# A change to a kernel

A Trainium2 kernel in raw Bass. Each change is traced through the code before it is run; then its result is given, and at the end why.

## The inputs

From the reference program:

~~~python
D_MODEL = 1024
BATCH = 1
SEQ = 256
DEPTH = 2
GRID_W = 64
CTX_LEN = 256
N_MIXERS = 2
N_ATTN_LAYERS = (DEPTH + N_MIXERS - 1) // N_MIXERS
N_LRU_LAYERS = DEPTH // N_MIXERS
HEAD_DIM = 64
N_HEADS = D_MODEL // HEAD_DIM
N_KV_HEADS = 4
GQA_GROUP = N_HEADS // N_KV_HEADS
WINDOW = 128
BLOCK = 128
ROPE_BASE = 10000.0
D_RNN = 1280
LRU_BLOCK_W = 256
N_LRU_BLOCKS = D_RNN // LRU_BLOCK_W
CONV_W = 4
CONV_LEFT = 2
LRU_C = 8.0
D_FF = 4 * D_MODEL
N_MOD = 6
EPS = 1e-6
NEG_INF = -1e30
DEPTH_2 = 1
N_Q_HEADS = 8
N_KV_HEADS_2 = 2
GQA_GROUP_2 = N_Q_HEADS // N_KV_HEADS_2
ATTN_W = N_Q_HEADS * HEAD_DIM
KV_W = N_KV_HEADS_2 * HEAD_DIM
Q_BLOCK = 128
ROPE_THETA = 10000.0
SSD_HEAD_DIM = 64
SSD_HEADS = 8
SSD_W = SSD_HEADS * SSD_HEAD_DIM
SSD_GROUPS = 2
HEADS_PER_GROUP = SSD_HEADS // SSD_GROUPS
D_STATE = 64
D_CONV = 7
CONV_CH = SSD_W + 2 * SSD_GROUPS * D_STATE
CHUNK = 128
SPLIT_SIZES = (ATTN_W, KV_W, KV_W, SSD_W, CONV_CH, 2 * SSD_HEADS, 2 * D_MODEL)
N_EXPERT_GROUPS = 4
def setup_inputs(seed=0):
    out = dict(first_inputs(seed))
    for name, value in second_inputs(seed + 1).items():
        if name != "x":
            out[name + "_2"] = value
    return out
def setup_inputs(seed=0):
    import zlib
    import numpy as np
    out = dict(_drawn_inputs(seed))
    spreads = {}
    factors = {'attn_sink': 8.0,
     'lru_conv_b': 2.769,
     'lru_b_a': 47.172,
     'lru_b_i': 23.423,
     'b_gate_2': 2.882,
     'q_norm_w_2': 8.0,
     'k_norm_w_2': 7.913,
     'conv_b_2': 3.245,
     'ssd_norm_w_2': 3.311,
     'b_router_group_2': 8.0,
     'b_router_expert_2': 20.876,
     'norm_ffn_w_2': 3.922}
    for name, (base, spread) in spreads.items():
        noise = np.random.default_rng([zlib.crc32(name.encode()), seed]).standard_normal(out[name].shape)
        drawn = base * np.exp(spread * noise) if base else spread * noise
        out[name] = __import__('jax').numpy.asarray(drawn.astype(out[name].dtype))
    for name, factor in factors.items():
        out[name] = (out[name] * factor).astype(out[name].dtype)
    return out
~~~

## The kernel

This version passes the check below. Parts that the changes do not touch are left out, as marked.

~~~python
import math
from contextlib import ExitStack
import numpy as np
import concourse.bass as bass
from concourse import mybir
from concourse.alu_op_type import AluOpType as ALU
ACT = mybir.ActivationFunctionType
F32 = mybir.dt.float32
F32R = mybir.dt.float32r
BF16 = mybir.dt.bfloat16
I32 = mybir.dt.int32
AX = mybir.AxisListType
ds = bass.ds
P = 128
# ... lines 15 to 21 left out
UNIT = 1024
NSTAGE = 4
NRING = 8
RNN = 1280
RB = 5
NEXP = 16
FE = 512
USED = "unit_used"
class Affine:
    def __init__(self, base, per=0, trips=1):
        self.base, self.per, self.trips = base, per, trips
    def at(self, lane):
        if self.per == 0:
            return self.base
        if lane.i is None:
            return self.base + self.per * (self.trips - 1)
        assert self.base > 0, "a wait on a register must stay positive"
        return lane.i * self.per + self.base
class Plan:
    def __init__(self, sem, psum):
        self.sem, self.psum = sem, psum
# ... lines 43 to 50 left out
class Lane:
    def __init__(self, eng, name, plan):
        self.eng, self.name, self.plan, self.sem = eng, name, plan, plan.sem
# ... lines 54 to 56 left out
        self.per, self.uper, self.unit_per, self.trips = {}, {}, 0, 1
        self.unit = 0
        self.ada = 0
    def at(self, name, value):
        v = value.at(self) if isinstance(value, Affine) else value
        assert not isinstance(v, int) or v > 0, (self.name, name, v)
        return self.sem(name), v
# ... lines 64 to 72 left out
    def take(self, key, b):
        k, per = self.plan.uses[b], self.uper.get(b, 0) if self.i is not None else 0
        self.plan.uses[b] += 1
        self.plan.entry[key] = {"b": b, "k": Affine(k + 1, per, self.trips)}
# ... lines 77 to 88 left out
    def loop(self, trips, per, units=0, banks=None):
        return _Loop(self, trips, per, units, banks or {})
class _Loop:
    def __init__(self, lane, trips, per, units, banks):
        self.lane, self.trips, self.per, self.units, self.banks = lane, trips, per, units, banks
    def __enter__(self):
        ln = self.lane
        self.start, self.unit0 = dict(ln.count), ln.unit
        self.uses0 = list(ln.plan.uses)
        self.cm = ln.eng.Fori(0, self.trips)
        ln.i = self.cm.__enter__()
        ln.per, ln.uper, ln.unit_per, ln.trips = self.per, self.banks, self.units, self.trips
        step = ln.name + "_step"
        if self.per.get(step):
            ln.last = (step, Affine(ln.count.get(step, 0), self.per[step]))
            ln.eng.wait_ge(*ln.own())
        else:
            ln.last = None
        return ln.i
    def __exit__(self, *a):
        if a[0]:
            return
        ln = self.lane
        self.cm.__exit__(*a)
        grown = {n: c - self.start.get(n, 0) for n, c in ln.count.items() if c != self.start.get(n, 0)}
        assert grown == self.per, (ln.name, "per trip", grown, "declared", self.per)
        for n, g in grown.items():
            ln.count[n] += g * (self.trips - 1)
        if self.banks:
            used = {b: ln.plan.uses[b] - self.uses0[b] for b in range(8) if ln.plan.uses[b] != self.uses0[b]}
            assert used == self.banks, (ln.name, "banks per trip", used, "declared", self.banks)
            for b, g in used.items():
                ln.plan.uses[b] += g * (self.trips - 1)
        assert ln.unit - self.unit0 == self.units, (ln.name, "units per trip", ln.unit - self.unit0)
        ln.unit += self.units * (self.trips - 1)
        ln.i, ln.per, ln.uper, ln.unit_per, ln.trips = None, {}, {}, 0, 1
        step = ln.name + "_step"
        ln.last = (step, Affine(ln.count.get(step, 0))) if ln.count.get(step) else None
def build(nc, x, c, ctx_in, c_ctx, ada_w, ada_b, norm_g, mlp_w1, mlp_w2, attn_w_qkv, attn_w_o, attn_sink,
# ... lines 128 to 132 left out
    with ExitStack() as stack:
# ... lines 134 to 138 left out
        def sem(name):
            if name not in sems:
                sems[name] = stack.enter_context(nc.semaphore(name))
            return sems[name]
        psum = [stack.enter_context(nc.psum_tensor(f"bank{b}", [P, 512], F32)) for b in range(8)]
        plan = Plan(sem, psum)
        stage = [sb(f"stage{s}", [P, UNIT]) for s in range(NSTAGE)]
        whi = [sb(f"weights_hi{s}", [P, UNIT], F32R) for s in range(NRING)]
        wlo = [sb(f"weights_lo{s}", [P, UNIT], F32R) for s in range(NRING)]
        XC = sb("x_and_ctx", [P, 4, D])
# ... lines 149 to 164 left out
        MC = sb("mod_cols", [P, 2, 6, KT, 2])
# ... lines 166 to 202 left out
        expert_stage = stage + [XC[:, 2, :], XC[:, 3, :], WORK[:, 10240:11264], WORK[:, 1024:2048]]
# ... lines 204 to 231 left out
        def gain(layer, r):
            return GM[:, layer * 32 + r * 8:layer * 32 + r * 8 + 8]
        def unit_of(kind, *args):
            if kind == "kn":
                w, k, n = args
                return (2, 512), w.rearrange("(k p) n -> p k n", p=P)[:, k:k + 2, n]
            if kind == "row":
                w, k = args
                return (1, 1024), w.rearrange("(k p) n -> p k n", p=P)[:, k:k + 1, :]
            if kind == "m":
                w, n = args
                return (KT, P), w.rearrange("(k p) n -> p k n", p=P)[:, :, n]
            if kind == "quad":
                w, k, n = args
                return (4, 256), w.rearrange("(k p) n -> p k n", p=P)[:, k:k + 4, n]
            if kind == "gate":
                w, n = args
                return (2, 2, 256), w[:, n].rearrange("a (k p) j -> p a k j", p=P)
        GATE_UNITS = [84 + 4 + 6 * n + 4 + j for n in range(RB - 1) for j in range(2)] + [84 + 4 + 24, 84 + 4 + 25]
# ... lines 251 to 253 left out
        def late(ln, u):
            return ln.i is None and TOTAL[0] and u >= first_expert_unit()
        def slot_of(ln, u):
            return (u - first_expert_unit()) % len(expert_stage) if late(ln, u) else u % NSTAGE
        def landing(ln, u):
            return expert_stage[slot_of(ln, u)] if late(ln, u) else stage[u % NSTAGE]
        def landings(u):
            return u // NSTAGE + 1 + sum(g <= u and g % NSTAGE == u % NSTAGE for g in GATE_UNITS)
        def ln_slice(start, size):
            return slice(start, start + size) if isinstance(start, int) else ds(start, size)
        def load_unit(sp, unit):
            u = sp.unit
            per = unit_step(sp)
            slot = slot_of(sp, u)
            if late(sp, u):
                before = u - len(expert_stage)
# ... lines 270 to 278 stand in the diff
                dst = dst.rearrange("p (a b) -> p a b", a=dims[0])
                sp.eng.dma_start(dst, src).then_inc(sem(f"stage{slot}_full"), 16)
            else:
                assert u in GATE_UNITS
                dst = dst.rearrange("p (a b c) -> p a b c", a=dims[0], b=dims[1])
                for a in range(2):
                    sp.eng.dma_start(dst[:, a], src[:, a]).then_inc(sem(f"stage{slot}_full"), 16)
            sp.unit += 1
        def unit_step(ln):
            return ln.unit_per if ln.i is not None else 0
        def landed(ln, u):
            per = unit_step(ln)
            if late(ln, u):
                first, slot = first_expert_unit(), slot_of(ln, u)
                already = landings(first - NSTAGE + slot) if slot < NSTAGE else 0
                return f"stage{slot}_full", 16 * (already + (u - first) // len(expert_stage) + 1)
            return f"stage{u % NSTAGE}_full", Affine(16 * landings(u), 16 * per // NSTAGE)
        CAP = {"act": 12, "dve": 12}
        def split_hi(act, n=1):
            for _ in range(n):
                u, per = act.unit, unit_step(act)
                if act.i is None and u >= CAP.get("act", TOTAL[0] - 12 * NEXP):
                    return
                if u >= NRING:
                    act.eng.wait_ge(*act.at(USED, Affine(u - NRING + 1, per)))
# ... lines 304 to 314 stand in the diff
                dve.eng.tensor_tensor(wlo[u % NRING][:], landing(dve, u)[:],
                                      whi[u % NRING][:].bitcast(F32), ALU.subtract).then_inc(sem("lo_ready"), 1)
# ... lines 317 to 323 stand in the diff
                v = t[u % NRING][:]
                views.append(v.rearrange("p (a b) -> p a b", a=shape[0]) if len(shape) == 2
                             else v.rearrange("p (a b c) -> p a b c", a=shape[0], b=shape[1]))
            return views
        def unit_end(pe, ins, key=None):
            ins.then_inc(sem(USED), 1)
            pe.last = (USED, Affine(pe.unit, unit_step(pe), pe.trips))
            if key is not None:
# ... lines 332 to 339 left out
        def norm_at(tag, what, n):
            return sem(f"norm_{what}"), n + (NORMS.index(tag) if what == "col" else 0)
        PAIRS, SINGLES = [(0, 1), (2, 3)], [(0,), (1,)]
        PARTS = {"n0b": PAIRS, "n1": PAIRS, "n1b": SINGLES, "n2": SINGLES, "n3": SINGLES}
# ... lines 344 to 346 left out
        def tile_at(tag, what, tt):
            names = list(PARTS)
            ahead = sum(len(PARTS[t]) * len(PARTS[t][0]) for t in names[:names.index(tag)])
            return sem(f"tile_{what}"), ahead + tt + 1
        def turned_at(tag, what, part, d):
            return sem(f"turned_{what}"), 16 * list(PARTS).index(tag) + KT * part + d + 1
# ... lines 353 to 374 left out
        def turn_act(act, tag, part, shift):
            cols, who = part_cols(tag, part), part if len(PARTS[tag][part]) == 2 else 0
            per = KT // len(TURN_BANKS[tag][part])
            for d in range(KT):
# ... lines 379 to 381 left out
                if not shift:
                    act.eng.activation(hhi[:, d, cols], ps, ACT.Copy,
                                       scale=colA[:, d, 0:1]).then_inc(*act.mark("turned_hi"))
                    continue
# ... lines 386 to 391 left out
        def turn_dve(dve, tag, part, shift):
            cols = part_cols(tag, part)
            per = KT // len(TURN_BANKS[tag][part])
            for d in range(KT):
                dve.eng.wait_ge(*turned_at(tag, "hi", part, d if shift else d - d % per + per - 1))
                if shift:
                    i = dve.eng.tensor_tensor(hlo[:, d, cols], tbuf[:, d % 2, cols], hhi[:, d, cols].bitcast(F32),
                                              ALU.subtract)
                else:
                    i = dve.eng.scalar_tensor_tensor(out=hlo[:, d, cols], in0=part_src(tag, part, d),
                                                     scalar=colA[:, d, 0:1], in1=hhi[:, d, cols].bitcast(F32),
                                                     op0=ALU.mult, op1=ALU.subtract)
# ... lines 404 to 474 left out
        def norm_dve2(dve, tag, tiles):
            width = 128 * len(tiles)
            for d in range(KT):
# ... lines 478 to 480 left out
                dve.eng.tensor_tensor(hlo[:, d, 0:width], tbuf[:, d % 2, 0:width],
                                      hhi[:, d, 0:width].bitcast(F32), ALU.subtract).then_inc(*dve.mark("norm_h"))
# ... lines 483 to 494 left out
        def ada_fills(p):
            return sum(ada_buf(j) == ada_buf(p) for j in range(p + 1) if (j < 8) == (p < 8))
# ... lines 497 to 500 left out
        def ring_before(p):
            pair = RING_PAIRS[ada_buf(p) - 6][1]
            return max(u for u in range(12) if u % NRING // 2 == pair) + 1
        def ada_load(g, first, end):
            for p in range(first, end):
                pair, k = p // 8, p % 8
                if ada_before(p) is not None:
                    g.wait_ge(sem("ada_used"), ada_before(p) + 1)
                elif ada_buf(p) >= 6:
                    g.wait_ge(sem(USED), ring_before(p))
# ... lines 511 to 544 left out
        def ada_dve(dve, pair):
            layer, m0 = pair // 3, 2 * (pair % 3)
# ... lines 547 to 550 left out
            for w in range(2):
                dst = MC[:, layer].rearrange("p m d w -> p w (m d)")[:, w, m0 * 8:m0 * 8 + 16]
# ... lines 553 to 577 left out
        def mlp_pe(pe, tag, ntt):
            T = ntt * P
            for what in MLP_ORDER:
# ... lines 581 to 590 left out
                else:
                    n, fp = int(what[1]), int(what[2])
                    wh, wl = unit_begin(pe, (2, 512))
                    for tt in range(ntt):
# ... lines 595 to 599 left out
                        for f in range(2):
                            if n == 0 and tt == 0:
                                pe.eng.wait_ge(*pe.at(tag + "_f", Affine(2 * fp + f + 1, 4)))
# ... lines 603 to 608 left out
        def mlp_act(act, tag, ntt, nsplit):
            T = ntt * P
            for m in range(4):
                act.eng.wait_ge(*act.filled((tag, "h", m)))
                ps = plan.bank((tag, "h", m))
                if m >= 2:
                    act.eng.wait_ge(*act.at(tag + "_f", Affine(m - 1, 4)))
# ... lines 616 to 620 left out
        def mlp_dve(dve, tag, ntt, Y, nsplit):
            T = ntt * P
            for m in range(4):
                dve.eng.wait_ge(*dve.at(tag + "_m", Affine(m + 1, 4)))
# ... lines 625 to 627 left out
                dve.eng.tensor_tensor(flo[:, m, 0:T], tbuf[:, m % 2, 0:T],
                                      fhi[:, m, 0:T].bitcast(F32), ALU.subtract).then_inc(*dve.mark(tag + "_f"))
                split_lo(dve, nsplit)
            for n in range(2):
                for tt in range(ntt):
# ... lines 633 to 635 left out
                    dst = Y[:, tt, n * 512:n * 512 + 512]
                    dve.eng.tensor_tensor(dst, dst, ps[:], ALU.add).then_inc(*dve.free(key))
# ... lines 638 to 640 left out
        def ff_at(group, what, n):
            names = list(FF)
            return sem(f"ff_{what}"), sum(FF[g] for g in names[:names.index(group)]) + n
        def release(pe, ins, u, key=None):
            ins.then_inc(sem(USED), 1)
            pe.last = (USED, Affine(u + 1))
            if key is not None:
                plan.entry[key]["full"] = pe.last
        def hidden_pe(pe, tag, part, m, views, cols, h_ready, last, unit):
# ... lines 650 to 658 left out
            if last:
                release(pe, mm, unit, (tag, part, m))
            else:
                mm.then_inc(*pe.fill((tag, part, m)))
        def hidden_act(act, group, idx, tag, part, m, cols):
            act.eng.wait_ge(*act.filled((tag, part, m)))
            if idx >= 2:
                act.eng.wait_ge(*ff_at(group, "lo", idx - 1))
# ... lines 667 to 669 left out
        def hidden_dve(dve, group, idx, m, cols):
            dve.eng.wait_ge(*ff_at(group, "hi", idx + 1))
# ... lines 672 to 674 left out
            dve.eng.tensor_tensor(flo[:, m, cols], tbuf[:, m % 2, cols], fhi[:, m, cols].bitcast(F32),
                                  ALU.subtract).then_inc(*dve.mark("ff_lo"))
        def mlp_first_y_pe(pe, tag, group, ntt):
            for n in range(2):
                for fp in range(2):
                    wh, wl = unit_begin(pe, (2, 512))
                    for tt in range(ntt):
                        key = (tag, "y", n, tt)
                        if fp == 0:
# ... lines 684 to 686 left out
                        for f in range(2):
                            half = 2 * tt // ntt
                            if n == 0 and 2 * tt % ntt == 0:
                                pe.eng.wait_ge(*ff_at(group, "lo", 4 * half + 2 * fp + f + 1))
                            tok = slice(tt * P, (tt + 1) * P)
                            mm = three(pe, psum[4 + tt][:], wh[:, f, :], wl[:, f, :], fhi[:, 2 * fp + f, tok],
                                       flo[:, 2 * fp + f, tok], fp == 0 and f == 0, fp == 1 and f == 1, False)
                        if fp == 1 and tt < ntt - 1:
                            mm.then_inc(*pe.fill(key))
                    unit_end(pe, mm, (tag, "y", n, ntt - 1) if fp == 1 else None)
# ... lines 697 to 704 left out
        def mlp_last_y_pe(pe, tag, group, tt, views, u0, f0, last):
            for n in range(2):
# ... lines 707 to 710 left out
                for fp in range(2):
                    if len(views) < 2 * n + fp + 1:
                        views.append(unit_begin(pe, (2, 512)))
                    wh, wl = views[2 * n + fp]
                    for f in range(2):
                        if n == 0:
                            pe.eng.wait_ge(*ff_at(group, "lo", f0 + 2 * fp + f + 1))
                        tok = slice(tt * P, (tt + 1) * P)
                        mm = three(pe, psum[bank][:], wh[:, f, :], wl[:, f, :], fhi[:, 2 * fp + f, tok],
                                   flo[:, 2 * fp + f, tok], fp == 0 and f == 0, fp == 1 and f == 1, False)
                    if last:
                        release(pe, mm, u0 + 2 * n + fp, (tag, "yl", n, tt) if fp else None)
                    elif fp:
                        mm.then_inc(*pe.fill((tag, "yl", n, tt)))
        def y_added_dve(dve, tag, tt, Y):
            for n in range(2):
                dve.eng.wait_ge(*dve.filled((tag, "yl", n, tt)))
                dst = Y[:, tt, n * 512:n * 512 + 512]
                i = dve.eng.tensor_tensor(dst, dst, plan.bank((tag, "yl", n, tt))[:], ALU.add)
# ... lines 730 to 734 left out
        def mlp_loop(ln, tag, ntt, trips, units, body):
            banks = {0: 2, 1: 1, 2: 1, **{4 + tt: 2 for tt in range(ntt)}}
            per = {"pe": {f"bank{4 + tt}_full": 2 for tt in range(ntt - 1)},
                   "act": {tag + "_m": 4}, "sp": {},
                   "dve": {"dve_step": 4, tag + "_f": 4}}[ln.name]
            with ln.loop(trips, per, units, banks if ln.name == "pe" else None) as i:
                body(i)
# ... lines 742 to 770 left out
        R, I, SUM, GT = work(0, 4, 512), work(2048, 4, 512), work(5120, 10, TX), work(7680, 10, TX)
# ... lines 772 to 807 left out
        def hidden_count(p):
            return sum(2 if dense(j) else 1 for j in range(p + 1))
        def dense_before(p):
            return sum(dense(j) for j in range(p))
# ... lines 812 to 830 left out
        def stream_sp(sp):
            for n in range(3):
                for kq in range(4):
                    load_unit(sp, unit_of("kn", attn_w_qkv[0], 2 * kq, slice(n * 512, n * 512 + 512)))
                    if n == 0 and kq == 3:
                        sp.eng.dma_start(rope[:].rearrange("p a b c -> p (a b c)"), rope_tables).then_inc(sem("tables"), 16)
                        sp.eng.dma_start(sink[:], attn_sink[0:1, :].to_broadcast([P, 16])).then_inc(sem("sinks"), 16)
            small_loads(sp.eng)
            for n in range(2):
                for kq in range(4):
                    if n == 1 and kq == 0:
                        ada_load(sp.eng, 8, 48)
                    load_unit(sp, unit_of("kn", attn_w_o[0], 2 * kq, slice(n * 512, n * 512 + 512)))
            def mlp_units(layer, group):
                for what in MLP_ORDER:
                    if what[0] == "h":
                        load_unit(sp, unit_of("m", mlp_w1[layer], ds(group * 512 + int(what[1]) * P, P)))
                    elif what[0] == "y":
                        n, fp = int(what[1]), int(what[2])
                        w = mlp_w2[layer].rearrange("(g k p) n -> p g k n", p=P, k=4)
                        load_unit(sp, ((2, 512), w[:, ds(group, 1), 2 * fp:2 * fp + 2, n * 512:n * 512 + 512]
                                       .rearrange("p g k n -> p (g k) n")))
            mlp_loop(sp, "m0", 4, 8, 8, lambda i: mlp_units(0, i))
            for m in range(4):
                load_unit(sp, unit_of("m", lru_w_in[0], slice(m * P, m * P + P)))
            for n in range(RB + 1):
                for m in (0, 1) if n < RB else ():
                    load_unit(sp, unit_of("m", lru_w_in[0], slice(RNN + (2 * n + m) * P, RNN + (2 * n + m + 1) * P)))
                for m in (0, 1) if 2 <= n < RB else ():
                    load_unit(sp, unit_of("m", lru_w_in[0], slice((2 * n + m) * P, (2 * n + m + 1) * P)))
                if n:
                    load_unit(sp, unit_of("gate", lru_w_a[0], n - 1))
                    load_unit(sp, unit_of("gate", lru_w_i[0], n - 1))
# ... lines 864 to 874 stand in the diff
            for k4 in range(2):
                load_unit(sp, unit_of("quad", W, 4 * k4, slice(512, 768)))
            gates_a, gates_b = [W[:, 2064 + i * D:2064 + (i + 1) * D] for i in range(2)]
            def columns(w, n, kk):
                for kp in range(kk):
                    load_unit(sp, unit_of("kn", w, 2 * kp, slice(n * 512, n * 512 + 512)))
            for m in (0, 1):
                load_unit(sp, unit_of("m", W, slice(1280 + m * P, 1280 + m * P + P)))
            columns(gates_a, 0, 4)
            for m in (2, 3, 4, 5):
                load_unit(sp, unit_of("m", W, slice(1280 + m * P, 1280 + m * P + P)))
            columns(gates_a, 1, 4)
            for kq in range(4):
                load_unit(sp, unit_of("kn", W, 2 * kq, slice(768, 1280)))
# ... lines 889 to 893 left out
            def matrix(w, e):
                return w[0].rearrange("e k n -> k e n")[:, ds(first[e // 4] + e % 4, 1), :].rearrange("k e n -> k (e n)")
            def up_units(w, e):
                for kq in range(4):
                    load_unit(sp, unit_of("kn", matrix(w, e), 2 * kq, slice(0, FE)))
            def down_units(e):
                for f in range(4):
                    load_unit(sp, unit_of("row", matrix(w2_2, e), f))
# ... lines 902 to 907 left out
        TOTAL[0] = sum((
            12 + 8,
            8 * 8,
            6 * RB + 2 * RB,
# ... lines 912 to 917 left out
        def _(t):
# ... lines 919 to 1037 left out
            u0, views = pe.unit, []
# ... lines 1039 to 1061 left out
            def first_hidden(tag, turn, cols, between):
                u0, views = pe.unit, []
# ... lines 1064 to 1115 left out
            def lru_gates(n):
                t.wait_ge(sem("u_split"), 2 * n + 2)
                for kind, b0 in (("a", 4), ("i", 0)):
                    wh, wl = unit_begin(pe, (2, 2, 256))
                    for md in range(4):
                        m, d = md // 2, md % 2
                        if plan.uses[b0 + md]:
                            t.wait_ge(*pe.bank_free(b0 + md))
# ... lines 1124 to 1128 left out
                        if md < 3:
                            mm.then_inc(*pe.fill((kind, n, md)))
# ... lines 1131 to 1453 left out
            group = rt(2, 2, 4)
# ... lines 1455 to 1528 left out
            def expert_down(p):
                c0 = TX * (p % 2)
                e = SEQ[p]
                for f in range(4):
                    wh, wl = unit_begin(pe, (1, 1024))
                    for n in range(2):
                        at = slice(n * 512, n * 512 + 512)
                        if dense(p):
# ... lines 1537 to 1549 left out
                            continue
# ... lines 1551 to 1593 left out
        def _(s):
# ... lines 1595 to 1606 left out
            s.wait_ge(*norm_at("n0", "col", 1))
# ... lines 1608 to 1623 left out
            def turned_x(n):
                for tt in (0, 1):
                    s.wait_ge(*act.filled(("turn", n, tt)))
                    ps = plan.bank(("turn", n, tt))
                    dst = qT[:, 4 * n:4 * n + 4, tt * P:(tt + 1) * P] if n < 2 else kT[:, :, tt * P:(tt + 1) * P]
                    w = 4 if n < 2 else 2
                    s.activation(dst, ps[:, 0:w * P].rearrange("p (a b) -> p a b", a=w), ACT.Copy).then_inc(*act.free(("turn", n, tt)))
# ... lines 1631 to 1686 left out
            s.wait_ge(*norm_at("n0b", "col", 1))
# ... lines 1688 to 1703 left out
            mlp_loop(act, "m0", 4, 6, 8, lambda i: mlp_act(act, "m0", 4, 1))
# ... lines 1705 to 1720 left out
            s.wait_ge(*norm_at("n1", "col", 1))
# ... lines 1722 to 1734 left out
            def lru_a(n):
                for m in (0, 1):
                    s.wait_ge(*act.filled(("rec", n, m)))
                    ps = plan.bank(("rec", n, m))
                    c = 2 * n + m
                    if n >= 2:
                        s.wait_ge(sem("u_used"), 4 * (n - 1))
                    s.activation(U[n % 2][:, m, :], ps[:], ACT.Identity, scale=params[:, 2, 20 + c:21 + c],
                                 bias=params[:, 2, 40 + c:41 + c]).then_inc(*act.mark("tap0"))
                if n >= 2:
# ... lines 1745 to 1754 stand in the diff
                        s.activation(dst[:, md, :], ps[:], ACT.Sigmoid,
                                     bias=params[:, 2, col + c:col + c + 1]).then_inc(*act.free((kind, n, md)))
                s.wait_ge(*act.own())
                s.wait_ge(sem("coef"), 1)
                for md in range(4):
                    c = (md % 2) * 10 + 2 * n + md // 2
                    s.activation(A[:, md, :], R[:, md, :], ACT.Exp, scale=coef[:, c:c + 1]).then_inc(*act.mark())
                s.wait_ge(*act.own())
# ... lines 1763 to 1769 stand in the diff
                    s.activation(R[:, md, :], R[:, md, :], ACT.Sqrt).then_inc(*act.mark("root"))
            lru_a(0)
            for n in range(RB):
# ... lines 1773 to 1789 stand in the diff
            for m in (0, 1):
                hidden_act(act, "m1_first", m, "m1f", 0, m, slice(0, P))
            turn_act(act, "n1b", 1, True)
            for m in (2, 3):
                hidden_act(act, "m1_first", m, "m1f", 0, m, slice(0, P))
            split_hi(act, 2)
            for m in range(4):
# ... lines 1797 to 1799 left out
            mlp_loop(act, "m1", 2, 6, 8, lambda i: mlp_act(act, "m1", 2, 1))
# ... lines 1801 to 1809 left out
            s.wait_ge(*norm_at("n2", "col", 1))
# ... lines 1811 to 1930 left out
            s.wait_ge(*norm_at("n3", "col", 1))
# ... lines 1932 to 1996 left out
        def _(v):
            dve = Lane(v, "dve", plan)
            def cols(layer, first, gain_row, name):
                for w in range(2):
                    v.scalar_tensor_tensor(out=colA[:, :, w], in0=MC[:, layer, first + 1, :, w], scalar=1.0,
                                           in1=gain(layer, gain_row), op0=ALU.add, op1=ALU.mult).then_inc(*dve.mark())
                v.tensor_copy(colB[:], MC[:, layer, first, :, :]).then_inc(*dve.mark(name))
            def gate_col(col, layer, mod, gain_row):
                v.tensor_tensor(col[:, :, 0], MC[:, layer, mod, :, 0], gain(layer, gain_row), ALU.mult).then_inc(*dve.mark())
                v.tensor_tensor(col[:, :, 1], MC[:, layer, mod, :, 1], gain(layer, gain_row), ALU.mult).then_inc(
# ... lines 2007 to 2073 left out
            def turned_ctx(n):
                for tt in (2, 3):
                    v.wait_ge(*dve.filled(("turn", n, tt)))
                    ps = plan.bank(("turn", n, tt))
                    dst = qT[:, 4 * n:4 * n + 4, tt * P:(tt + 1) * P] if n < 2 else kT[:, :, tt * P:(tt + 1) * P]
                    w = 4 if n < 2 else 2
                    v.tensor_copy(dst, ps[:, 0:w * P].rearrange("p (a b) -> p a b", a=w)).then_inc(*dve.free(("turn", n, tt)))
# ... lines 2081 to 2094 left out
            for h in range(34):
# ... lines 2096 to 2124 left out
                if h >= 3 and h % 2:
# ... lines 2126 to 2133 left out
                    v.tensor_tensor(hlo[:, chunks, tok], ov, hhi[:, chunks, tok].bitcast(F32),
                                    ALU.subtract).then_inc(*dve.free(("O", b)))
# ... lines 2136 to 2184 left out
            for hi, w, lo in ((wdt_hi, wdt, wdt_lo), (wrt_hi, wrt, wrt_lo)):
                v.tensor_copy(hi[:], w[:]).then_inc(*dve.mark())
                v.wait_ge(*dve.own())
                v.tensor_tensor(lo[:], w[:], hi[:].bitcast(F32), ALU.subtract).then_inc(*dve.mark())
# ... lines 2189 to 2193 left out
            mlp_loop(dve, "m0", 4, 6, 8, lambda i: mlp_dve(dve, "m0", 4, Y4, 1))
# ... lines 2195 to 2227 left out
            def conv_taps(ps, dst, col, taps, centre, seqs, key):
                src = ps[:, 0:seqs * TX].rearrange("p (s t) -> p s t", s=seqs)
                o = dst.rearrange("p (s t) -> p s t", s=seqs)
                rest = [j for j in range(taps) if j != centre]
                for j in rest:
# ... lines 2233 to 2235 left out
                    i = v.scalar_tensor_tensor(out=a, in0=b_, scalar=col(j), in1=a, op0=ALU.mult, op1=ALU.add)
# ... lines 2237 to 2242 left out
            def lru_conv(n):
                for m in (0, 1):
# ... lines 2245 to 2253 left out
                    v.tensor_tensor(flo[:, o, :], U[n % 2][:, m, :], fhi[:, o, :].bitcast(F32),
                                    ALU.subtract).then_inc(*dve.mark("u_split"))
                split_lo(dve, 4)
            def lru_d1(n):
                for md in range(4):
                    v.wait_ge(*dve.freed(("i", n, md)))
                    v.tensor_tensor(I[:, md, :], I[:, md, :], U[n % 2][:, md // 2, :], ALU.mult).then_inc(*dve.mark("u_used"))
                    v.wait_ge(sem("tanh"), 4 * n + md + 1)
                    v.tensor_tensor(tbuf[:, md % 2, :], A[:, md, :], A[:, md, :], ALU.mult).then_inc(*dve.mark())
                    v.wait_ge(*dve.own())
                    v.scalar_tensor_tensor(out=R[:, md, :], in0=tbuf[:, md % 2, :], scalar=1.0,
                                           in1=R[:, md, :], op0=ALU.add, op1=ALU.mult).then_inc(*dve.mark("ratio"))
                split_lo(dve, 2)
            def lru_d2(n):
                for md in range(4):
                    v.wait_ge(sem("root"), 4 * n + md + 1)
                    v.tensor_tensor(I[:, md, :], R[:, md, :], I[:, md, :], ALU.mult).then_inc(*dve.mark())
                    v.wait_ge(*dve.own())
                    if md % 2 == 0:
                        v.tensor_tensor_scan(R[:, md, TX:512], A[:, md, TX:512], I[:, md, TX:512], 0.0,
                                             ALU.mult, ALU.add).then_inc(*dve.mark())
                        v.wait_ge(*dve.own())
                        v.tensor_tensor_scan(R[:, md, 0:TX], A[:, md, 0:TX], I[:, md, 0:TX],
                                             R[:, md, 511:512], ALU.mult, ALU.add).then_inc(*dve.mark())
                        v.wait_ge(*dve.own())
                    else:
                        v.tensor_tensor_scan(R[:, md, ::-1], A[:, md, ::-1], I[:, md, ::-1], 0.0,
                                             ALU.mult, ALU.add).then_inc(*dve.mark())
                        v.wait_ge(*dve.own())
                        v.tensor_tensor(SUM[:, 2 * n + md // 2, :], R[:, md - 1, 0:TX], R[:, md, 0:TX],
                                        ALU.add).then_inc(*dve.mark("lru_sum"))
                        v.wait_ge(*dve.own())
            def lru_out(k):
                if k == 0:
                    v.wait_ge(*dve.freed(("gelu", RB - 1)))
# ... lines 2289 to 2292 left out
                v.tensor_tensor(rnn_tile(hlo, k), SUM[:, k, :], rnn_tile(hhi, k).bitcast(F32),
                                ALU.subtract).then_inc(*dve.mark("lru_y"))
            lru_conv(0)
            for n in range(RB):
                if n + 1 < RB:
                    lru_conv(n + 1)
                if n + 1 == RB:
                    for k in range(2 * RB - 2):
                        lru_out(k)
                lru_d1(n)
                if n + 1 == RB:
                    split_lo(dve, 4)
# ... lines 2305 to 2310 stand in the diff
                    v.wait_ge(*squared_at("n1b", tt, n))
                    v.tensor_tensor(Y2[:, tt, n * 512:n * 512 + 512], plan.bank(("lo", n, tt))[:],
                                    rows_1[:, 0, n * 512:n * 512 + 512], ALU.mult).then_inc(*dve.free(("lo", n, tt)))
                v.wait_ge(*dve.own())
            for tt in TWO:
# ... lines 2316 to 2324 stand in the diff
            for m in (2, 3):
                hidden_dve(dve, "m1_first", m, m, slice(0, P))
            split_lo(dve, 2)
            for m in range(4):
                hidden_dve(dve, "m1_first", 4 + m, m, slice(P, TX))
                split_lo(dve, 1)
            mlp_first_y_dve(dve, "m1f", 2, Y2, (1, 1))
# ... lines 2332 to 2337 left out
            v.tensor_tensor(bias_rows[32:64, :], ada_m[32:64, :], spare_r[32:64, :].bitcast(F32),
                            ALU.subtract).then_inc(*dve.mark("bias_split"))
# ... lines 2340 to 2342 left out
            mlp_loop(dve, "m1", 2, 6, 8, lambda i: mlp_dve(dve, "m1", 2, Y2, 1))
# ... lines 2344 to 2395 left out
            for m in range(6):
                if m == 2:
                    split_lo(dve, 4)
                if m == 4:
# ... lines 2400 to 2407 left out
                    v.scalar_tensor_tensor(out=scr[:, 0, 0:32], in0=scr[:, 4, 0:32], scalar=2.0,
                                           in1=scr[:, 0, 0:32], op0=ALU.mult, op1=ALU.subtract).then_inc(*dve.mark("dt_abs"))
# ... lines 2410 to 2415 left out
            for b in range(5):
# ... lines 2417 to 2426 left out
                if b:
# ... lines 2428 to 2435 left out
                    for par in range(2):
# ... lines 2437 to 2439 left out
                        i = v.tensor_tensor(flo[r, 2 * g0:2 * g0 + 2, tok], ov[r, par],
                                            fhi[r, 2 * g0:2 * g0 + 2, tok].bitcast(F32), ALU.subtract)
# ... lines 2442 to 2463 left out
            v.tensor_tensor(dta_lo[:], dta, dta_hi[:].bitcast(F32), ALU.subtract).then_inc(*dve.mark("dta"))
            v.wait_ge(*dve.own())
            split_lo(dve, 4)
            for n in range(2):
                for tt in TWO:
                    v.wait_ge(*dve.filled(("ao", n, tt)))
                    ps = plan.bank(("ao", n, tt))
                    dst = gt2[:, tt, n * 512:n * 512 + 512]
                    v.wait_ge(*dve.freed(("gate2", n, tt)))
                    v.tensor_tensor(dst, dst, ps[:], ALU.mult).then_inc(*dve.free(("ao", n, tt)))
# ... lines 2474 to 2530 left out
            for d in range(4):
# ... lines 2532 to 2534 left out
                v.tensor_tensor(hlo[:, d, TX:512], tbuf[:, d % 2, 0:TX], hhi[:, d, TX:512].bitcast(F32),
                                ALU.subtract).then_inc(*dve.mark("s_h"))
            split_lo(dve, 4)
            for n in range(2):
                for tt in TWO:
# ... lines 2540 to 2542 left out
                    dst = gt2[:, tt, n * 512:n * 512 + 512]
# ... lines 2544 to 2546 left out
                    v.tensor_tensor(dst, dst, src, ALU.add).then_inc(*dve.mark("merged"))
            for d in range(KT):
# ... lines 2549 to 2551 left out
                v.tensor_tensor(hlo[:, d, 0:TX], tbuf[:, d % 2, 0:TX], hhi[:, d, 0:TX].bitcast(F32),
                                ALU.subtract).then_inc(*dve.mark("m_h"))
            split_lo(dve, 8)
            for tt in TWO:
                for n in range(2):
                    v.wait_ge(*dve.filled(("wo2", n, tt)))
                    ps = plan.bank(("wo2", n, tt))
                    dst = XC[:, tt, n * 512:n * 512 + 512]
                    v.tensor_tensor(dst, dst, ps[:], ALU.add).then_inc(*dve.free(("wo2", n, tt)))
# ... lines 2561 to 2567 left out
            def first_max(dst, src, top, spare):
                v.tensor_reduce(top, src, AX.X, ALU.max).then_inc(*dve.mark())
                v.wait_ge(*dve.own())
                v.tensor_tensor(dst, src, each(top), ALU.is_equal).then_inc(*dve.mark())
                v.wait_ge(*dve.own())
                v.tensor_tensor(dst, dst, prio[:].unsqueeze(1).to_broadcast([P, 2, 4]), ALU.mult).then_inc(*dve.mark())
                v.wait_ge(*dve.own())
                v.tensor_reduce(spare, dst, AX.X, ALU.max).then_inc(*dve.mark())
                v.wait_ge(*dve.own())
                v.tensor_tensor(dst, dst, each(spare), ALU.is_equal).then_inc(*dve.mark())
                v.wait_ge(*dve.own())
            for tt in TWO:
                v.wait_ge(sem("xn_hi"), tt + 1)
                v.tensor_tensor(XNL[:, tt, :], xn0[:, tt, :], XNH[:, tt, :].bitcast(F32),
                                ALU.subtract).then_inc(*dve.mark("xn_lo"))
            L, group, o1, weight = rt(0, 2, 20), rt(2, 2, 4), rt(3, 2, 4), rt(4, 2, 4)
# ... lines 2584 to 2592 left out
            v.tensor_tensor(logit[:, :, 0:4], L[:, :, 0:4], each(gm), ALU.subtract).then_inc(*dve.mark("r_group"))
            v.wait_ge(*dve.own())
            fine = rt(8, 2, 4, 4)
            for tt in TWO:
                v.tensor_tensor(fine[:, tt], L[:, tt, 4:20].rearrange("p (g k) -> p g k", g=4),
                                group[:, tt, :].unsqueeze(2).to_broadcast([P, 4, 4]), ALU.mult).then_inc(*dve.mark())
# ... lines 2599 to 2632 left out
            v.tensor_tensor(slot, slot, group, ALU.mult).then_inc(*dve.mark())
# ... lines 2634 to 2642 left out
            v.tensor_tensor(logit[:, :, 4], f2, f1, ALU.subtract).then_inc(*dve.mark("r_logit"))
# ... lines 2644 to 2657 left out
            v.tensor_tensor(o1, group, wide.unsqueeze(1).to_broadcast([P, 2, 4]), ALU.mult).then_inc(*dve.mark())
# ... lines 2659 to 2664 left out
            for d in range(KT):
                v.wait_ge(sem("g_hi"), d + 1)
                ps = plan.bank(("gather", d))
                v.scalar_tensor_tensor(out=hlo[:, d, TX:512], in0=ps[:, 0:TX], scalar=colA[:, d, 0:1],
                                       in1=hhi[:, d, TX:512].bitcast(F32), op0=ALU.mult,
                                       op1=ALU.subtract).then_inc(*dve.mark())
                v.scalar_tensor_tensor(out=G3L[:, d, :], in0=ps[:, TX:384], scalar=colA[:, d, 0:1],
                                       in1=G3H[:, d, :].bitcast(F32), op0=ALU.mult,
                                       op1=ALU.subtract).then_inc(*dve.free(("gather", d)))
# ... lines 2674 to 2695 left out
            def expert_hidden_lo(p):
                c0 = TX * (p % 2)
                if dense(p):
                    for half in range(2):
                        v.wait_ge(sem("e_hi"), hidden_count(p - 1) + half + 1)
                        ms = slice(2 * half, 2 * half + 2)
                        v.tensor_tensor(flo[:, ms, c0:c0 + TX], silu_buf[:, half, :].rearrange("p (m t) -> p m t", m=2),
                                        fhi[:, ms, c0:c0 + TX].bitcast(F32), ALU.subtract).then_inc(*dve.mark("e_f"))
# ... lines 2704 to 2706 left out
                v.tensor_tensor(flo[:, :, c0:c0 + P], ps[:].rearrange("p (f t) -> p f t", f=4),
                                fhi[:, :, c0:c0 + P].bitcast(F32), ALU.subtract).then_inc(*dve.free(("T", p)))
            def expert_sum(p, n):
                e = SEQ[p]
                for tt in TWO:
                    v.wait_ge(*dve.filled(("ey", p, n, tt)))
                    ps = plan.bank(("ey", p, n, tt))
                    dst = XC[:, tt, n * 512:n * 512 + 512]
                    v.scalar_tensor_tensor(out=dst, in0=ps[:], scalar=comb[:, tt, e:e + 1], in1=dst, op0=ALU.mult,
                                           op1=ALU.add).then_inc(*dve.free(("ey", p, n, tt)))
                v.wait_ge(*dve.own())
            def block_lo(b):
                for n in range(2):
# ... lines 2720 to 2722 left out
                    v.tensor_tensor(Yhl[:, 2 * (b % 2) + 1, at], ps[:], Yhl[:, 2 * (b % 2), at].bitcast(F32),
                                    ALU.subtract).then_inc(*dve.free(("y", b, n)))
            def block_sum(b, n):
                for tt in TWO:
                    v.wait_ge(*dve.filled(("sc", b, n, tt)))
                    ps = plan.bank(("sc", b, n, tt))
                    dst = XC[:, tt, n * 512:n * 512 + 512]
                    v.tensor_tensor(dst, dst, ps[:], ALU.add).then_inc(*dve.free(("sc", b, n, tt)))
# ... lines 2731 to 2758 left out
        def _(g):
# ... lines 2760 to 2781 left out
                            pattern=[[1, P]], channel_multiplier=-1).then_inc(*pool.mark("const"))
            g.wait_ge(*pool.own())
            ada_load(g, 6, 8)
            g.memset(bias_pick[:], 0.0).then_inc(*pool.mark())
            g.wait_ge(*pool.own())
            g.affine_select(out=bias_pick[:], in_=bias_pick[:], compare_op=ALU.not_equal, fill=1.0, base=0,
                            pattern=[[-1, 4]], channel_multiplier=1).then_inc(*pool.mark())
# ... lines 2789 to 2794 stand in the diff
                g.memset(TRI0[:, d], 1.0).then_inc(*pool.mark())
                g.wait_ge(*pool.own())
                g.affine_select(out=TRI0[:, d], in_=TRI0[:, d], compare_op=ALU.is_ge, fill=0.0, base=0,
                                pattern=[[-P if d == 0 else P, 2], [1 if d == 0 else -1, TX]],
                                channel_multiplier=-1 if d == 0 else 1).then_inc(*pool.mark("tri"))
                g.wait_ge(*pool.own())
            for k in range(4):
# ... lines 2802 to 2823 left out
_INS = ['x', 'c', 'ctx', 'c_ctx', 'ada_w', 'ada_b', 'norm_g', 'mlp_w1', 'mlp_w2', 'attn_w_qkv', 'attn_w_o',
# ... lines 2825 to 2829 left out
def rope_constants():
# ... lines 2831 to 2833 left out
    row, col = (pos // grid).astype(np.float32), (pos % grid).astype(np.float32)
    r, k = row[:, None] * inv, col[:, None] * inv
# ... lines 2836 to 2839 left out
def kernel(**inputs):
# ... lines 2841 to 2846 left out
    for name in _INS:
        a = _np.ascontiguousarray(inputs[name])
        arrays[f"in_{name}_dram"] = a
        args.append(nc.dram_tensor(f"in_{name}_dram", a.shape, _mybir.dt.from_np(a.dtype), kind="ExternalInput").ap())
    a = rope_constants()
    arrays["rope_tables_dram"] = a
    args.append(nc.dram_tensor("rope_tables_dram", a.shape, _mybir.dt.from_np(a.dtype), kind="ExternalInput").ap())
    for i, (shape, dtype) in enumerate(_OUTS):
        dt = _mybir.dt.from_np(_np.dtype(dtype))
        args.append(nc.dram_tensor(f"out_{i}_dram", shape, dt, kind="ExternalOutput").ap())
# ... lines 2857 to 2860 left out
~~~

## The check

Each version is built for the chip and then run in the instruction-level simulator with its race detector on. The run must end, and the outputs must be finite and agree with the reference within bounds. A version can fail by a data race, a semaphore race, a deadlock, NaN or inf, wrong values, a read of memory that it has not written, or a refusal by the build. The simulator fills memory that was never written with NaN and refuses most reads of bytes that still belong to an earlier tile.

## Change 1, to the kernel above

~~~diff
--- before.py
+++ after.py
@@ -270,9 +270,9 @@
                 if before < first_expert_unit():
                     before = u - NSTAGE if slot < NSTAGE else -1
                 if before >= 0:
-                    sp.eng.wait_ge(sem("lo_ready"), before + 1)
+                    sp.eng.wait_ge(*lo_at(sp, before, 0))
             elif u >= NSTAGE:
-                sp.eng.wait_ge(*sp.at("lo_ready", Affine(u - NSTAGE + 1, per)))
+                sp.eng.wait_ge(*lo_at(sp, u - NSTAGE, per))
             dims, src = unit
             dst = landing(sp, u)[:]
             if len(dims) == 2:
@@ -304,11 +304,25 @@
                 act.eng.wait_ge(*act.at(*landed(act, u)))
                 act.eng.activation(whi[u % NRING][:], landing(act, u)[:], ACT.Copy).then_inc(sem("hi_ready"), 1)
                 act.unit += 1
+        LATE_OUT = [84 + 30 + j for j in range(4, 10)]
+        def lo_at(ln, u, per):
+            if ln.i is None and u in LATE_OUT:
+                return sem("lo_ready_pool"), LATE_OUT.index(u) + 1
+            return ln.at("lo_ready", Affine(u + 1 - sum(j < u for j in LATE_OUT), per))
+        def split_lo_pool(g):
+            for u in LATE_OUT:
+                g.wait_ge(sem(USED), u - NRING + 1)
+                g.wait_ge(sem("hi_ready"), u + 1)
+                g.tensor_tensor(wlo[u % NRING][:], stage[u % NSTAGE][:], whi[u % NRING][:].bitcast(F32),
+                                ALU.subtract).then_inc(sem("lo_ready_pool"), 1)
         def split_lo(dve, n=1):
             for _ in range(n):
                 u, per = dve.unit, unit_step(dve)
                 if dve.i is None and u >= CAP.get("dve", TOTAL[0] - 12 * NEXP):
                     return
+                if dve.i is None and u in LATE_OUT:
+                    dve.unit += 1
+                    continue
                 if u >= NRING:
                     dve.eng.wait_ge(*dve.at(USED, Affine(u - NRING + 1, per)))
                 dve.eng.wait_ge(*dve.at("hi_ready", Affine(u + 1, per)))
@@ -317,7 +331,7 @@
                 dve.unit += 1
         def unit_begin(pe, shape):
             u, per = pe.unit, unit_step(pe)
-            pe.eng.wait_ge(*pe.at("lo_ready", Affine(u + 1, per)))
+            pe.eng.wait_ge(*lo_at(pe, u, per))
             pe.unit += 1
             views = []
             for t in (whi, wlo):
@@ -864,11 +878,11 @@
             for kp in range(RB):
                 for n in range(2):
                     load_unit(sp, unit_of("kn", lru_w_out[0], 2 * kp, slice(n * 512, n * 512 + 512)))
+            mlp_loop(sp, "m1", 2, 8, 8, lambda i: mlp_units(1, i))
             sp.eng.wait_ge(sem("bias_zero"), 1)
             for r in (0, 32):
                 sp.eng.dma_start(ada_m[r:r + 4, :], b_gate_2.rearrange("l (a b) -> (l a) b", b=512)).then_inc(
                     sem("bias_in"), 16)
-            mlp_loop(sp, "m1", 2, 8, 8, lambda i: mlp_units(1, i))
             W = w_in_2[0]
             for kq in range(4):
                 load_unit(sp, unit_of("kn", W, 2 * kq, slice(0, 512)))
@@ -1745,10 +1759,10 @@
                     lru_gelu(n)
                 split_hi(act, 4)
             def lru_b(n):
-                if n:
-                    s.wait_ge(sem("lru_sum"), 2 * n)
-                for kind, dst, col in (("a", R, 50), ("i", I, 70)):
-                    for md in range(4):
+                for m, kind, dst, col in ((0, "a", R, 50), (0, "i", I, 70), (1, "a", R, 50), (1, "i", I, 70)):
+                    if n and kind == "a":
+                        s.wait_ge(sem("lru_sum"), 2 * n - 1 + m)
+                    for md in (2 * m, 2 * m + 1):
                         c = (md % 2) * 10 + 2 * n + md // 2
                         s.wait_ge(*act.filled((kind, n, md)))
                         ps = plan.bank((kind, n, md))
@@ -1763,7 +1777,8 @@
                 for md in range(4):
                     c = (md % 2) * 10 + 2 * n + md // 2
                     s.activation(R[:, md, :], R[:, md, :], ACT.Tanh, scale=ncoef[:, c:c + 1]).then_inc(*act.mark("tanh"))
-                split_hi(act, 2)
+                if n < RB - 1:
+                    split_hi(act, 2)
             def lru_c(n):
                 for md in range(4):
                     s.wait_ge(sem("ratio"), 4 * n + md + 1)
@@ -1773,17 +1788,18 @@
                 if n + 1 < RB:
                     lru_a(n + 1)
                 lru_b(n)
-                if n + 1 == RB:
+                lru_c(n)
+                if n + 2 == RB:
                     split_hi(act, 4)
-                lru_c(n)
+            split_hi(act, 4)
             s.wait_ge(sem("u_used"), 4 * RB)
             spread_act(act, "g1a", rows_1[:, 0:1, :], 1)
             spread_act(act, "g1b", rows_1[:, 1:2, :], 1)
+            split_hi(act, 2)
             for tt in TWO:
                 y_stats_act(act, tt, [(act.filled(("lo", n, tt)), plan.bank(("lo", n, tt))[:], spare[:, n, :])
                                       for n in range(2)], "y_root")
                 x_stats("n1b", tt, xn_a[:, tt, :])
-                split_hi(act, 2)
             s.wait_ge(*norm_at("n1b", "col", 1))
             turn_act(act, "n1b", 0, True)
             split_hi(act, 2)
@@ -2305,6 +2321,7 @@
                 lru_d2(n)
             for k in (2 * RB - 2, 2 * RB - 1):
                 lru_out(k)
+            split_lo(dve, 4)
             def lo_gated(tt):
                 for n in range(2):
                     v.wait_ge(*dve.freed(("g1a", 0, n)))
@@ -2316,9 +2333,8 @@
                 lo_gated(tt)
                 x_new_dve(dve, "n1b", tt, Y2[:, tt, :])
                 xn_dve(dve, "n1b", tt, xn_a[:, tt, :])
-                split_lo(dve, 2 if tt == 0 else 0)
             turn_dve(dve, "n1b", 0, True)
-            split_lo(dve, 4)
+            split_lo(dve, 2)
             for m in (0, 1):
                 hidden_dve(dve, "m1_first", m, m, slice(0, P))
             turn_dve(dve, "n1b", 1, True)
@@ -2789,6 +2805,7 @@
             g.wait_ge(*pool.own())
             g.affine_select(out=bias_pick[:], in_=bias_pick[:], compare_op=ALU.not_equal, fill=1.0, base=-32,
                             pattern=[[-1, 4]], channel_multiplier=1).then_inc(*pool.mark("bias_pick"))
+            split_lo_pool(g)
             g.wait_ge(*tile_at("n1b", "x", 0))
             g.memset(ada_m[:], 0.0).then_inc(*pool.mark("bias_zero"))
             for d in range(2):
~~~

### Trace

1. The diff, hunk by hunk.
   - load_unit: both stage-reuse waits now go through lo_at(sp, u-4, per).
   - New names: LATE_OUT = 118..123, lo_at, split_lo_pool, and semaphore "lo_ready_pool". split_lo skips LATE_OUT outside loops.
   - unit_begin waits through lo_at.
   - stream_sp: the b_gate_2 loads into ada_m move behind the m1 loop.
   - lru_b goes by halves m of R and I, waiting for lru_sum 2n-1+m.
   - Act lane: split_hi calls and lru_c move.
   - DVE lane: split_lo calls move in two hunks.
   - GpSimd: split_lo_pool(g) stands before the wait on tile_at("n1b", ...).

2. Unit numbers come first. stream_sp loads 12 + 8 = 20 units, then `mlp_loop(sp, "m0", 4, 8, 8, ...)` adds 64, giving 84. The LRU input stream has 4 units; n=0 has 2; n=1 has 2+2; n=2, 3, 4 have 6 each; n=5 has 2. That is 30, giving 114. This agrees with GATE_UNITS, whose last entries are 84+4+24 and 84+4+25 = 112 and 113. lru_w_out takes 5*2 = 10 units, 114..123. The m1 loop therefore starts with sp.unit = 124, and LATE_OUT is the last six output units.

3. Is the pool split itself sound? For u=118 it waits USED >= 111 (unit 110, the last user of ring slot 6) and hi_ready >= 119, then writes wlo[6] from stage[2]. The hi wait covers both the landing and whi. Operands are SBUF only, and the Trainium skill forbids GpSimd only PSUM (the PSUM page). Unit 122 reuses stage 2 and waits lo_ready_pool >= 1, which is unit 118's completion. Ring slot 6 is next written for unit 126 after USED >= 119. This closes.

4. Do the lo_ready counts outside loops hold? The DVE increments for units 0..117, giving 118; it skips 118..123; unit 124 makes 119. PE at u=124 in its unrolled first group: `u + 1 - sum(j < u for j in LATE_OUT)` = 125-6 = 119. PE at u=117: 118-0 = 118. For 118..123 the pool semaphore serves, values 1..6. sp outside the loop at u=121: before = 117, value 118. At u=123: before = 119, pool value 2. Correct.

5. The same function inside the loops. In m0, u is at most 83 and the sum is 0, so nothing changes. In m1 the PE, act and DVE lanes run six trips after an unrolled first group. Their loop begins at unit 132, the sum is 6, and the base for PE is 133-6 = 127 with 8 per trip. Correct for those lanes.

6. The sp lane differs: it runs all 8 groups inside the loop, from unit 124. The wait is `sp.eng.wait_ge(*lo_at(sp, u - NSTAGE, per))` with u=124, so lo_at receives 120 and per 8. Does it choose the pool semaphore? The test is `if ln.i is None and u in LATE_OUT`. Inside the loop ln.i is a register, so the branch is not taken.
   The value is then Affine(120 + 1 - 2, 8): only 118 and 119 are below 120. Affine.at returns `lane.i * self.per + self.base`, which is 119 + 8*i.

7. What must have happened for lo_ready to be 119? By step 4, units 0..117 give 118, and the 119th increment is the DVE split of unit 124. That split waits `dve.eng.wait_ge(*dve.at("hi_ready", Affine(u + 1, per)))` = 125. The act split of 124 waits `act.eng.wait_ge(*act.at(*landed(act, u)))`, the landing of unit 124 in stage 0. The load of unit 124 is the dma_start that stands behind the sp wait for 119. So sp waits for the split of the unit it has not yet loaded.

8. Can any other increment reach 119 first? Pool splits increment "lo_ready_pool", a separate semaphore. The DVE cannot skip ahead, since its units run in order and hi_ready also needs the landing. The old wait of 121 + 8*i relied on lo_ready equalling the unit count, so no spare increments to it were available there. The cycle sp -> DVE -> act -> sp has no exit.

9. The other sp slots of the trip: u=125 gives 122-3 = 119, u=126 gives 123-4 = 119, u=127 gives 124-5 = 119. u=128 gives 125-6 = 119, where 119 is the proper value. A later trip shows the base is wrong too: i=1, u=132 needs unit 128, count 123, but the wait is 127, which is unit 132 itself. At i=4 it needs 147 and asks 151; at i=7 it needs 171 and asks 175. The first four loads of every trip would wait on themselves, and the first trip already never passes.

10. lru_b: does the early half overwrite data still read? For n=1, m=0 the wait is lru_sum >= 1. The DVE marks lru_sum after SUM[:, 0], the last read of R[:, 0:2]; the reads of I[:, 0:2] precede it. For m=1 the wait is 2. For n=4 the values are 7 and 8. Banks 4..7 hold "a" and 0..3 hold "i". Act now drains i 0,1 before a 2,3, while PE fills all of "a" first, so PE needs no free of this trip's a 2,3 to reach "i". Closes.

11. Split totals. Act before: 2 + 4 + 2*2 + 2 = 12. After: 4 (at n=3) + 4 + 2 + 2 = 12. DVE before: 4 + 2 + 4 = 10; after: 4 + 4 + 2 = 10, with LATE_OUT passed over. No unit is lost. Whether the earlier act splits at n=3 always find USED advanced rests partly on omitted PE lines; at worst that would also be a hang.

12. The ada_m move: the DMA still waits `sem("bias_zero")`, set by the memset behind split_lo_pool. The pool needs only loads of 118..123, which sp has issued before the loop, so this adds no cycle. But the DMA now stands behind the blocked m1 loop, so it never runs.

13. Weighing: the pool split, the halved lru_b and the moved splits show no race in the printed lines. The in-loop sp wait of 119 for loading unit 124 can be met only by unit 124's own split, on every schedule. The forecast is that the sp queue blocks at the first m1 load, act, DVE and PE wait behind it, and the run never ends.

Verdict before the run: it deadlocks (chance of passing: 3 in 100).

### Result

The version deadlocked.

~~~text
DeadlockException: Deadlock detected!
simulate(): machine quiescent with 19 timeline(s) still parked — deadlock:
  core 0 I-12511: parked on SemWait { wait: SyncWait { sync_type: semaphore, id: 177, ant_name: Some("hi_ready"), wait_mode: sem_ge_imm, wait_value: Some(125), wait_reg: None }, receive_overhead_ns: 7 }
  core 0 I-14525: parked on SemWait { wait: SyncWait { sync_type: semaphore, id: 190, ant_name: Some("tile_x"), wait_mode: sem_ge_imm, wait_value: Some(9), wait_reg: None }, receive_overhead_ns: 35 }
  core 0 I-15765: parked on SemWait { wait: SyncWait { sync_type: semaphore, id: 119, ant_name: Some("lo_ready"), wait_mode: sem_ge_reg, wait_value: None, wait_reg: Some("SP_tmp_14848") }, receive_overhead_ns: 0 }
[cut]
~~~

## Trying a fix

Steps 6 to 9 found it: "hi_ready" 125 is unit 124's split, and "lo_ready" in "SP_tmp_14848" is likely step 6's 119; the message is cut. Slots 120..123 need the pool count plus all six skips. ada_m's load behind the m1 loop repeats the cycle, so it moves too.

~~~diff
--- before.py
+++ after.py
@@ -273,4 +273,6 @@
                     sp.eng.wait_ge(*lo_at(sp, before, 0))
             elif u >= NSTAGE:
+                if sp.i is not None and u - NSTAGE in LATE_OUT:
+                    sp.eng.wait_ge(sem("lo_ready_pool"), LATE_OUT.index(u - NSTAGE) + 1)
                 sp.eng.wait_ge(*lo_at(sp, u - NSTAGE, per))
             dims, src = unit
@@ -309,5 +311,6 @@
             if ln.i is None and u in LATE_OUT:
                 return sem("lo_ready_pool"), LATE_OUT.index(u) + 1
-            return ln.at("lo_ready", Affine(u + 1 - sum(j < u for j in LATE_OUT), per))
+            skipped = len(LATE_OUT) if u in LATE_OUT else sum(j < u for j in LATE_OUT)
+            return ln.at("lo_ready", Affine(u + 1 - skipped, per))
         def split_lo_pool(g):
             for u in LATE_OUT:
@@ -880,8 +883,4 @@
                     load_unit(sp, unit_of("kn", lru_w_out[0], 2 * kp, slice(n * 512, n * 512 + 512)))
             mlp_loop(sp, "m1", 2, 8, 8, lambda i: mlp_units(1, i))
-            sp.eng.wait_ge(sem("bias_zero"), 1)
-            for r in (0, 32):
-                sp.eng.dma_start(ada_m[r:r + 4, :], b_gate_2.rearrange("l (a b) -> (l a) b", b=512)).then_inc(
-                    sem("bias_in"), 16)
             W = w_in_2[0]
             for kq in range(4):
@@ -2809,4 +2808,8 @@
             g.wait_ge(*tile_at("n1b", "x", 0))
             g.memset(ada_m[:], 0.0).then_inc(*pool.mark("bias_zero"))
+            g.wait_ge(sem("bias_zero"), 1)
+            for r in (0, 32):
+                g.dma_start(ada_m[r:r + 4, :], b_gate_2.rearrange("l (a b) -> (l a) b", b=512)).then_inc(
+                    sem("bias_in"), 16)
             for d in range(2):
                 g.memset(TRI0[:, d], 1.0).then_inc(*pool.mark())
~~~

Trip 0 waits for pool counts 3..6 and lo_ready 115..118, both reachable; trip 1 asks 123..126, units 128..131. The DVE reads ada_m before its m1 loop, likely behind bias_in, while sp would load it only after eight groups that need later DVE splits. Loading from GpSimd behind bias_zero avoids that without restoring a wait ahead of unit 124. The risk is left-out lines around bias_in and the split order; passing is likelier than not. Chance of passing: 80 in 100.

The patched version passed the check.

The run confirms that both edits together end the deadlock; neither was tested alone, and the patched version was not run on a chip. The fault is cured. The change's place for the `ada_m` loads is given up: they go from the sync queue to Pool's. That they repeat "the cycle" is too firm: theirs would be a second one through the DVE loop, likely, as any "bias_in" wait is left out.

## Why change 1 failed

A per-trip affine wait names one semaphore and one line of counts, so it must fit the first trip too, whose look-back units lie before the loop. Before the change "lo_ready" equalled the unit count, and 121 + 8*i was right for every trip.

Likewise, a load that a consumer needs before its loop must not stand behind a producer loop that needs the consumer's later trips. The old place of the `ada_m` loads ahead of the m1 loop protected this.

Both rules come from the code's order and arithmetic; the runs confirm the first. A chip would hang too (not run): the Trainium skill's page on debugging hangs lists unsatisfiable semaphore waits as a cause.

The trace in hindsight. The forecast was right, and steps 6 and 7 decided it: 119 asked, 118 available.

Step 1 is false in "both stage-reuse waits now go through lo_at(sp, u-4, per)": the wait of the late units is `lo_at(sp, before, 0)`, where `before` is mostly `u - len(expert_stage)`.

Step 9 is false in "The first four loads of every trip would wait on themselves": only the first does. Units 125..127 ask 119, the split of unit 124; units 133..135 ask 127, the split of unit 132.

Step 12 is false in "the pool needs only loads of 118..123": the memset also follows the wait on `tile_at("n1b", "x", 0)`. Its "so this adds no cycle" is likely false too: the DVE reads `ada_m` for "bias_split" before its m1 loop. The first run stopped too early to show that, and the patched version moved these loads, so no run tested it.

Step 5 calls the base right for PE, act and DVE, but only sp and PE call `lo_at`; its PE loop rests on left-out lines. Its "Their loop begins at unit 132" is likely false for act and DVE, whose splits run ahead of PE: the printed DVE calls after unit 124's split take at least eight more units before the m1 loop. Step 11 leaves a doubt on omitted PE lines; the passing run saw no such hang.

To carry over. When some increments of a counted semaphore move to a second one, evaluate each waiter's first loop trip with its own unit number: a per-trip affine wait cannot switch semaphores, so look-back units whose increments moved need other cover, such as a wait of their own on the second semaphore, or unrolled waits.
